# A change to a kernel

A Trainium2 kernel in Tile for eight cores. Each change is traced through the code before it is run; then its result is given, and at the end why.

## The reference

~~~python
import jax, jax.numpy as jnp
from jax import lax
import numpy as np
D_MODEL = 4096
BATCH = 1
SEQ = 512
DEPTH = 1
N_MIXERS = 2
HEAD_DIM = 64
N_Q_HEADS = D_MODEL // HEAD_DIM
N_KV_HEADS = N_Q_HEADS // 8
GROUP = N_Q_HEADS // N_KV_HEADS
ATTN_INNER = N_Q_HEADS * HEAD_DIM
KV_DIM = N_KV_HEADS * HEAD_DIM
ATTN_IN_COLS = 2 * ATTN_INNER + 2 * KV_DIM
WINDOW = 128
BLOCK = 128
CONV_INNER = D_MODEL
CONV_WIDTH = 31
CONV_IN_COLS = 3 * CONV_INNER
N_ATTN_LAYERS = (DEPTH + N_MIXERS - 1) // N_MIXERS
N_CONV_LAYERS = DEPTH // N_MIXERS
EPS = 1e-5
kernel_name = "hybrid_swa_sink_conformer_conv"
def rms_norm(x, g):
    xf = x.astype(jnp.float32)
    xf = xf * lax.rsqrt(jnp.mean(xf * xf, axis=-1, keepdims=True) + EPS)
    return (xf * g.astype(jnp.float32)).astype(x.dtype)
def layer_norm(x, g, b):
    xf = x.astype(jnp.float32)
    mu = jnp.mean(xf, axis=-1, keepdims=True)
    var = jnp.mean(jnp.square(xf - mu), axis=-1, keepdims=True)
    y = (xf - mu) * lax.rsqrt(var + EPS) * g.astype(jnp.float32) + b.astype(jnp.float32)
    return y.astype(x.dtype)
def banded_sink_attention(q, k, v, sinks):
    B, S = q.shape[0], q.shape[1]
    nb = S // BLOCK
    qb = q.reshape(B, nb, BLOCK, N_KV_HEADS, GROUP, HEAD_DIM)
    kb = k.reshape(B, nb, BLOCK, N_KV_HEADS, HEAD_DIM)
    vb = v.reshape(B, nb, BLOCK, N_KV_HEADS, HEAD_DIM)
    kk = jnp.concatenate([jnp.concatenate([jnp.zeros_like(kb[:, :1]), kb[:, :-1]], axis=1), kb], axis=2)
    vv = jnp.concatenate([jnp.concatenate([jnp.zeros_like(vb[:, :1]), vb[:, :-1]], axis=1), vb], axis=2)
    scale = HEAD_DIM ** -0.5
    s = jnp.einsum('bnqkgd,bnskd->bnkgqs', qb, kk).astype(jnp.float32) * scale
    qi = jnp.arange(BLOCK)[:, None]
    kj = jnp.arange(2 * BLOCK)[None, :]
    diff = BLOCK + qi - kj
    band = (diff >= 0) & (diff < WINDOW)
    valid_prev = (jnp.arange(nb)[:, None, None] > 0) | (kj >= BLOCK)[None]
    mask = band[None] & valid_prev
    s = jnp.where(mask[None, :, None, None], s, -jnp.inf)
    sink = sinks.astype(jnp.float32).reshape(N_KV_HEADS, GROUP)[None, None, :, :, None, None]
    m = jnp.maximum(jnp.max(s, axis=-1, keepdims=True), sink)
    e = jnp.exp(s - m)
    p = e / (jnp.sum(e, axis=-1, keepdims=True) + jnp.exp(sink - m))
    o = jnp.einsum('bnkgqs,bnskd->bnqkgd', p.astype(v.dtype), vv)
    return o.reshape(B, S, ATTN_INNER)
def attention_mixer(h, w_in, b_in, sinks, w_out, b_out):
    B, S, _ = h.shape
    proj = h @ w_in + b_in
    q, k, v, z = jnp.split(proj, [ATTN_INNER, ATTN_INNER + KV_DIM, ATTN_INNER + 2 * KV_DIM], axis=-1)
    q = q.reshape(B, S, N_Q_HEADS, HEAD_DIM)
    k = k.reshape(B, S, N_KV_HEADS, HEAD_DIM)
    v = v.reshape(B, S, N_KV_HEADS, HEAD_DIM)
    o = banded_sink_attention(q, k, v, sinks)
    return (o * jax.nn.silu(z)) @ w_out + b_out
def conformer_conv_mixer(h, w_in, b_in, dw_w, dw_b, ln_g, ln_b, w_out, b_out):
    proj = h @ w_in + b_in
    a, g, z = jnp.split(proj, 3, axis=-1)
    u = a * jax.nn.sigmoid(g)
    u = lax.conv_general_dilated(
        u, dw_w[:, None, :].astype(u.dtype), window_strides=(1,),
        padding=[(CONV_WIDTH - 1, 0)], dimension_numbers=('NWC', 'WIO', 'NWC'),
        feature_group_count=CONV_INNER) + dw_b
    u = jax.nn.silu(layer_norm(u, ln_g, ln_b))
    return (u * jax.nn.silu(z)) @ w_out + b_out
def setup_float32(seed: int = 0) -> dict:
    key = jax.random.key(0)
    ks = jax.random.split(key, 18)
    nrm = jax.random.normal
    NA, NC = N_ATTN_LAYERS, N_CONV_LAYERS
    return {
        "x": nrm(ks[0], (BATCH, SEQ, D_MODEL), jnp.float32),
        "norm_g": 1.0 + 0.01 * nrm(ks[1], (DEPTH, D_MODEL), jnp.float32),
        "attn_w_in": nrm(ks[2], (NA, D_MODEL, ATTN_IN_COLS), jnp.float32) * D_MODEL ** -0.5,
        "attn_b_in": 0.01 * nrm(ks[3], (NA, ATTN_IN_COLS), jnp.float32),
        "attn_sinks": 0.5 * nrm(ks[4], (NA, N_Q_HEADS), jnp.float32),
        "attn_w_out": nrm(ks[5], (NA, ATTN_INNER, D_MODEL), jnp.float32) * ATTN_INNER ** -0.5,
        "attn_b_out": 0.01 * nrm(ks[6], (NA, D_MODEL), jnp.float32),
        "conv_w_in": nrm(ks[7], (NC, D_MODEL, CONV_IN_COLS), jnp.float32) * D_MODEL ** -0.5,
        "conv_b_in": 0.01 * nrm(ks[8], (NC, CONV_IN_COLS), jnp.float32),
        "conv_dw_w": nrm(ks[9], (NC, CONV_WIDTH, CONV_INNER), jnp.float32) * CONV_WIDTH ** -0.5,
        "conv_dw_b": 0.01 * nrm(ks[10], (NC, CONV_INNER), jnp.float32),
        "conv_ln_g": 1.0 + 0.01 * nrm(ks[11], (NC, CONV_INNER), jnp.float32),
        "conv_ln_b": 0.01 * nrm(ks[12], (NC, CONV_INNER), jnp.float32),
        "conv_w_out": nrm(ks[13], (NC, CONV_INNER, D_MODEL), jnp.float32) * CONV_INNER ** -0.5,
        "conv_b_out": 0.01 * nrm(ks[14], (NC, D_MODEL), jnp.float32),
        "final_g": 1.0 + 0.01 * nrm(ks[15], (D_MODEL,), jnp.float32),
    }
def reference_float32(x, norm_g, attn_w_in, attn_b_in, attn_sinks, attn_w_out, attn_b_out,
              conv_w_in, conv_b_in, conv_dw_w, conv_dw_b, conv_ln_g, conv_ln_b,
              conv_w_out, conv_b_out, final_g):
    for i in range(DEPTH):
        h = rms_norm(x, norm_g[i])
        j = i // N_MIXERS
        if i % N_MIXERS == 0:
            x = x + attention_mixer(h, attn_w_in[j], attn_b_in[j], attn_sinks[j],
                                    attn_w_out[j], attn_b_out[j])
        else:
            x = x + conformer_conv_mixer(h, conv_w_in[j], conv_b_in[j], conv_dw_w[j], conv_dw_b[j],
                                         conv_ln_g[j], conv_ln_b[j], conv_w_out[j], conv_b_out[j])
    return rms_norm(x, final_g)
_drawn_inputs = setup_float32
def setup_float32(seed=0):
    import zlib
    import numpy as np
    out = dict(_drawn_inputs(seed))
    spreads = {}
    factors = {'norm_g': 8.0,
     'attn_b_in': 8.0,
     'attn_sinks': 64.0,
     'attn_b_out': 200.0,
     'final_g': 180.856}
    for name, (base, spread) in spreads.items():
        noise = np.random.default_rng([zlib.crc32(name.encode()), seed]).standard_normal(out[name].shape)
        drawn = base * np.exp(spread * noise) if base else spread * noise
        out[name] = __import__('jax').numpy.asarray(drawn.astype(out[name].dtype))
    for name, factor in factors.items():
        out[name] = (out[name] * factor).astype(out[name].dtype)
    return out
def setup_inputs():
    return {k: jnp.asarray(v).astype(jnp.bfloat16) for k, v in setup_float32(0).items()}
def reference(**inputs):
    out = reference_float32(**{k: v.astype(jnp.float32) for k, v in inputs.items()})
    return jax.tree.map(lambda v: v.astype(jnp.bfloat16), out)
~~~

## The kernel

This version passes the check below.

~~~python
from concourse import bass, mybir
from concourse.replica_groups import PhysicalAddress, get_dma_mask_from_physical, logical_to_physical_core_id
BF = mybir.dt.bfloat16
F16 = mybir.dt.float16
F32 = mybir.dt.float32
ALU = mybir.AluOpType
ACTF = mybir.ActivationFunctionType
AX = mybir.AxisListType
PSUM = bass.MemoryType.PSUM
ALL8 = ("core_a", "core_b", "hbm")
GROUPS = [list(range(8))]
EPS = 1e-5
D = 4096
NEG = -1.0e30
XSCALE = 2.0 ** -6
def _root_route(arm):
    first = arm.logical - arm.logical % 8
    root = PhysicalAddress.from_phys(logical_to_physical_core_id(first))
    masks = [get_dma_mask_from_physical(logical_to_physical_core_id(first + r), root.phys) for r in range(8)]
    return root, masks
def input_shard_spec():
    return {
        "attn_sinks": (None, ALL8),
        "attn_w_out": (None, None, ALL8),
        "attn_b_out": (None, ALL8),
        "final_g": (ALL8,),
    }
def kernel(tc, ins, outs):
    nc = tc.nc
    x = ins["x"][0]
    w_in = ins["attn_w_in"][0]
    b_in = ins["attn_b_in"][0]
    w_out = ins["attn_w_out"][0]
    b_out = ins["attn_b_out"]
    sinks = ins["attn_sinks"]
    norm_g = ins["norm_g"]
    final_g = ins["final_g"]
    out = outs[0]
    pid_act = nc.scalar.partition_id()
    wv = w_in.rearrange("(k p) c -> p k c", p=128)
    wo = w_out.rearrange("(k p) c -> p k c", p=128)
    from contextlib import ExitStack
    with ExitStack() as es:
        const = es.enter_context(tc.sbuf_pool(name="const", bufs=1))
        big = es.enter_context(tc.sbuf_pool(name="big", bufs=1))
        wpool = es.enter_context(tc.sbuf_pool(name="wpool", bufs=16))
        sqp = es.enter_context(tc.sbuf_pool(name="sqp", bufs=1))
        xgp = es.enter_context(tc.sbuf_pool(name="xgp", bufs=1))
        kvp = es.enter_context(tc.sbuf_pool(name="kvp", bufs=1))
        small = es.enter_context(tc.sbuf_pool(name="small", bufs=4))
        work = es.enter_context(tc.sbuf_pool(name="work", bufs=2))
        accp = es.enter_context(tc.psum_pool(name="accp", bufs=5))
        sp = es.enter_context(tc.psum_pool(name="sp", bufs=2))
        ptp = es.enter_context(tc.psum_pool(name="ptp", bufs=1))
        es.enter_context(tc.manual_schedule(engines={
            mybir.EngineType.PE, mybir.EngineType.SP, mybir.EngineType.Activation, mybir.EngineType.DVE}))
        warm = const.tile([128, 512], BF, name="warm")
        nc.vector.memset(warm[:], 0.0)
        warm_ps = ptp.tile([128, 512], F32, name="pt_ps")
        for _ in range(9):
            nc.tensor.matmul(warm_ps[:], lhsT=warm[:, 0:128], rhs=warm[:], start=True, stop=True)
        xg = xgp.tile([128, 32, 512], BF, name="xg", offset=0)
        wkv = kvp.tile([128, 32, 128], BF, name="wkv", offset=0)
        def load_kv(k0, k1, eng, pid):
            for j in range(2):
                eng.dma_start(wkv[:, k0:k1, 64 * j:64 * j + 64],
                              wv[:, k0:k1, bass.ds(pid * 64 + (4096 + 512 * j), 64)])
        def new_w():
            return wpool.tile([128, 4, 512], BF, name="w")
        def load_w(t, g, base, eng, pid, a=0, b=4):
            eng.dma_start(t[:, a:b, :], wv[:, 4 * g + a:4 * g + b, bass.ds(pid * 512 + base, 512)])
        wQ = [new_w() for _ in range(8)]
        load_w(wQ[0], 0, 0, nc.scalar, pid_act, 0, 2)
        load_kv(0, 4, nc.scalar, pid_act)
        load_w(wQ[0], 0, 0, nc.scalar, pid_act, 2, 4)
        load_w(wQ[1], 1, 0, nc.scalar, pid_act, 0, 2)
        load_kv(4, 8, nc.scalar, pid_act)
        load_w(wQ[1], 1, 0, nc.scalar, pid_act, 2, 4)
        gT_b = const.tile([128, 1, 32], BF, name="gT_b")
        gT = const.tile([128, 32], F32, name="gT")
        sq_acc = sqp.tile([128, 2, 512], F32, name="sq_acc", offset=0)
        nsq = 0
        adds = []
        kv_after = {2: (8, 12), 6: (12, 20), 20: (20, 32)}
        w_after = {2: (2,), 6: (3,), 16: (4,), 20: (5,), 28: (6, 7)}
        with tc.sbuf_pool(name="stage", bufs=4) as stage:
            for k0, k1 in [(0, 2), (2, 4), (4, 6), (6, 8)] + [(4 * i, 4 * i + 4) for i in range(2, 8)]:
                n = k1 - k0
                xt = stage.tile([128, 4, 512], BF, name="xt")
                nc.sync.dma_start_transpose(xt[:, 0:n, :], x[:, 128 * k0:128 * k1])
                if k0 == 0:
                    nc.sync.dma_start_transpose(gT_b[:], norm_g[0].rearrange("(k p) -> k p", p=128))
                    nc.vector.tensor_scalar(gT[:], gT_b[:, 0, :], XSCALE, None, ALU.mult)
                for k in range(k0, k1):
                    nc.vector.tensor_scalar(xg[:, k, :], xt[:, k - k0, :], gT[:, k:k + 1], None, ALU.mult)
                if k0 == 0:
                    nc.scalar.activation(sq_acc[:], xt[:, 0:2, :], ACTF.Square)
                else:
                    for a in range(0, n, 2):
                        sq = sqp.tile([128, 2, 512], F32, name=f"sq{nsq % 3}", offset=4096 * (1 + nsq % 3))
                        nsq += 1
                        nc.scalar.activation(sq[:], xt[:, a:a + 2, :], ACTF.Square)
                        adds.append(sq)
                if k0 >= 6:
                    for sq in adds:
                        nc.vector.tensor_tensor(sq_acc[:], sq_acc[:], sq[:], ALU.add)
                    adds = []
                if k0 == 12:
                    pid = nc.sync.partition_id()
                eng, eng_pid = (nc.scalar, pid_act) if k0 < 12 else (nc.sync, pid)
                if k0 in kv_after and k0 >= 12:
                    load_kv(*kv_after[k0], eng, eng_pid)
                for g in w_after.get(k0, ()):
                    load_w(wQ[g], g, 0, eng, eng_pid)
                if k0 in kv_after and k0 < 12:
                    load_kv(*kv_after[k0], eng, eng_pid)
        bq_b = const.tile([128, 9], BF, name="bq_b")
        bias = const.tile([128, 9], F32, name="bias")
        bv = b_in.rearrange("(c p) -> p c", p=128)
        with nc.allow_non_contiguous_dma("per-partition biases"):
            nc.sync.dma_start(bq_b[:, 0:4], bv[:, bass.ds(pid * 4, 4)])
            nc.sync.dma_start(bq_b[:, 4:8], bv[:, bass.ds(pid * 4 + 40, 4)])
            bk = b_in.unsqueeze(1)
            nc.sync.dma_start(bq_b[0:64, 8:9], bk[bass.ds(pid * 64 + 4096, 64), :])
            nc.sync.dma_start(bq_b[64:128, 8:9], bk[bass.ds(pid * 64 + 4608, 64), :])
        sink_b = const.tile([128, 8], BF, name="sink_b")
        nc.sync.dma_start(sink_b[:], sinks.broadcast_to([128, 8]))
        wZ = []
        for g in range(8):
            wZ.append(new_w())
            load_w(wZ[g], g, 5120, nc.sync, pid)
        attn = es.enter_context(tc.sbuf_pool(name="attn", bufs=2))
        ident_f = const.tile([128, 128], F32, name="ident_f")
        nc.gpsimd.memset(ident_f[:], 0.0)
        nc.gpsimd.affine_select(out=ident_f[:], in_=ident_f[:], compare_op=ALU.not_equal, fill=1.0, base=0,
                                pattern=[[-1, 128]], channel_multiplier=1)
        ident_b = const.tile([128, 128], BF, name="ident_b")
        nc.gpsimd.tensor_copy(ident_b[:], ident_f[:])
        tiny = const.tile([128, 1], F32, name="tiny")
        ones_b = const.tile([128, 128], BF, name="ones_b")
        nc.gpsimd.memset(ones_b[:], 1.0)
        eps_x = const.tile([128, 1], F32, name="eps_x")
        nc.gpsimd.memset(eps_x[:], EPS * XSCALE * XSCALE)
        eps_o = const.tile([128, 1], F32, name="eps_o")
        nc.gpsimd.memset(eps_o[:], EPS)
        mask = const.tile([128, 256], F32, name="mask")
        nc.gpsimd.memset(mask[:], 0.0)
        nc.gpsimd.affine_select(out=mask[:], in_=mask[:], compare_op=ALU.is_gt, fill=NEG, base=0,
                                pattern=[[1, 256]], channel_multiplier=-1)
        nc.gpsimd.affine_select(out=mask[:], in_=mask[:], compare_op=ALU.is_ge, fill=NEG, base=128,
                                pattern=[[-1, 256]], channel_multiplier=1)
        kz = const.tile([128, 2, 512], F16, name="kz")
        nc.gpsimd.memset(kz[:], 0.0)
        vt = const.tile([128, 4, 64], BF, name="vt")
        nc.gpsimd.tensor_copy(bias[:], bq_b[:])
        halfb = const.tile([128, 4], F32, name="halfb")
        nc.gpsimd.tensor_scalar(halfb[:], bias[:, 4:8], 0.5, None, ALU.mult)
        sink_f = const.tile([128, 8], F32, name="sink_f")
        nc.gpsimd.tensor_copy(sink_f[:], sink_b[:])
        accA = [accp.tile([128, 512], F32, name="acc") for _ in range(5)]
        def mm_a(c, k):
            w = wkv[:, k, :] if c == 0 else wQ[k // 4][:, k % 4, 128 * (c - 1):128 * c]
            nc.tensor.matmul(accA[c][:], lhsT=w, rhs=xg[:, k, :], start=(k == 0), stop=(k == 31))
        KSUM, KSEQ = 27, 28
        for k in range(KSUM):
            for c in (1, 2, 3, 4, 0):
                mm_a(c, k)
        nc.scalar.activation(tiny[:], eps_x[:], ACTF.Sqrt)
        sqh = work.tile([128, 512], BF, name="th")
        nc.vector.tensor_tensor(sqh[:], sq_acc[:, 0, :], sq_acc[:, 1, :], ALU.add)
        ssum_ps = ptp.tile([128, 512], F32, name="pt_ps")
        nc.tensor.matmul(ssum_ps[:], lhsT=ones_b[:], rhs=sqh[:], start=True, stop=True)
        std = work.tile([128, 512], F32, name="zb")
        nc.scalar.activation(std[:], ssum_ps[:], ACTF.Sqrt, bias=eps_x[:], scale=XSCALE * XSCALE / D)
        rstd_bc = const.tile([128, 512], F32, name="rstd_bc")
        nc.vector.reciprocal(rstd_bc[:], std[:])
        for k in range(KSUM, KSEQ):
            for c in (1, 2, 3, 4, 0):
                mm_a(c, k)
        for c in range(5):
            for k in range(KSEQ, 32):
                mm_a(c, k)
        qT = const.tile([128, 4, 512], F16, name="qT")
        kvT = const.tile([128, 512], BF, name="kvT")
        gate = const.tile([128, 4, 512], BF, name="gate")
        def scaled(ps):
            t = work.tile([128, 512], F32, name="t")
            nc.vector.tensor_tensor(t[:], ps[:], rstd_bc[:], ALU.mult)
            return t
        def evac_k():
            t = scaled(accA[0])
            nc.vector.tensor_scalar(kz[0:64, 0, :], t[0:64, :], bias[0:64, 8:9], None, ALU.add)
            nc.scalar.activation(kvT[:], t[:], ACTF.Identity, bias=bias[:, 8:9])
            nc.vector.tensor_copy(kz[64:128, 1, :], kz[0:64, 0, :])
        def evac_v():
            nc.sync.dma_start_transpose(vt[:], kvT[64:128, :])
        def evac_q(c):
            t = scaled(accA[1 + c])
            nc.scalar.activation(qT[:, c, :], t[:], ACTF.Identity, bias=bias[:, c:c + 1])
        z_ps, o_ps, att = {}, {}, {}
        def z_mm(c, k):
            if k == 0:
                z_ps[c] = accp.tile([128, 512], F32, name="acc")
            nc.tensor.matmul(z_ps[c][:], lhsT=wZ[k // 4][:, k % 4, 128 * c:128 * c + 128], rhs=xg[:, k, :],
                             start=(k == 0), stop=(k == 31))
        zt = {}
        def z_act(c):
            t = scaled(z_ps[c])
            th = work.tile([128, 512], BF, name="th")
            nc.scalar.activation(th[:], t[:], ACTF.Tanh, bias=halfb[:, c:c + 1], scale=0.5)
            zb = work.tile([128, 512], F32, name="zb")
            nc.scalar.activation(zb[:], t[:], ACTF.Identity, bias=halfb[:, c:c + 1], scale=0.5)
            zt[c] = th, zb
        def z_gate(c):
            th, zb = zt[c]
            nc.vector.scalar_tensor_tensor(gate[:, c, :], th[:], 1.0, zb[:], ALU.add, ALU.mult)
        def scores(c, i):
            if i == 0:
                m = small.tile([128, 4, 2], F32, name="m")
                s_sb = attn.tile([128, 4, 2, 256], F32, name="s_sb")
                att[c] = m, s_sb
            m, s_sb = att[c]
            w = 128 if i == 0 else 256
            s_ps = sp.tile([128, 2, 256], F32, name="s_ps")
            nc.tensor.matmul(s_ps[:, :, 0:w], lhsT=qT[:, c, 128 * i:128 * i + 128],
                             rhs=kz[:, :, 128 * (i + 1) - w:128 * (i + 1)], start=True, stop=True)
            for h in range(2):
                nc.vector.tensor_tensor_reduce(
                    out=s_sb[:, i, h, 0:w], in0=s_ps[:, h, 0:w], in1=mask[:, 256 - w:256], scale=0.125,
                    scalar=sink_f[:, 2 * c + h:2 * c + h + 1], op0=ALU.add, op1=ALU.max, accum_out=m[:, i, h:h + 1])
        def maxima(c):
            m, s_sb = att[c]
            nm = small.tile([128, 4, 2], F32, name="nm")
            nc.vector.tensor_scalar(nm[:], m[:], -1.0, None, ALU.mult)
            es_ = small.tile([128, 4, 2], F32, name="es")
            nc.vector.tensor_tensor(es_[:], nm[:], sink_f[:, 2 * c:2 * c + 2].unsqueeze(1).broadcast_to([128, 4, 2]), ALU.add)
            nc.scalar.activation(es_[:], es_[:], ACTF.Exp)
            den = small.tile([128, 4, 2], F32, name="den")
            rd = small.tile([128, 4, 2], F32, name="rd")
            p = attn.tile([128, 2, 4, 256], BF, name="p")
            att[c] = p, s_sb, nm, den, es_, rd, []
        def exps(c, h):
            p, s_sb, nm, den, *_ = att[c]
            for i in range(4):
                w = 128 if i == 0 else 256
                nc.scalar.activation(p[:, h, i, 256 - w:256], s_sb[:, i, h, 0:w], ACTF.Exp, bias=nm[:, i, h:h + 1],
                                     accum_out=den[:, i, h:h + 1])
        def normed(c, h):
            p, _, _, den, es_, rd, _ = att[c]
            nc.vector.tensor_tensor(rd[:, :, h], den[:, :, h], es_[:, :, h], ALU.add)
            nc.vector.reciprocal(rd[:, :, h], rd[:, :, h])
            for i in range(4):
                w = 128 if i == 0 else 256
                nc.vector.tensor_scalar(p[:, h, i, 256 - w:256], p[:, h, i, 256 - w:256], rd[:, i, h:h + 1], None, ALU.mult)
        def transposed(c, h):
            p, *_, pts = att[c]
            pt = attn.tile([128, 7, 128], BF, name=f"pt{h}")
            flat = p[:, h, :, :].rearrange("p i k -> p (i k)")
            nc.sync.dma_start_transpose(pt[:], flat[:, 128:1024])
            pts.append(pt)
        def weighted(*pairs):
            for c in pairs:
                *_, pts = att[c]
                o_ps[c] = accp.tile([128, 512], F32, name="acc")
                for i in range(4):
                    for kb in range(max(i - 1, 0), i + 1):
                        n = 0 if i == 0 else 2 * i - 1 + (kb - i + 1)
                        for h in range(2):
                            nc.tensor.matmul(o_ps[c][64 * h:64 * h + 64, 128 * i:128 * i + 128], lhsT=vt[:, kb, :],
                                             rhs=pts[h][:, n, :], start=(kb == max(i - 1, 0)), stop=(kb == i))
        every = [big.tile([128, 8, 1024], BF, name="every0"), sqp.tile([128, 8, 1024], BF, name="every1", offset=0)]
        mine = [big.tile([128, 1024], BF, name=f"mine{i}") for i in range(2)]
        def gated(c):
            nc.vector.tensor_tensor(mine[c // 2][:, 512 * (c % 2):512 * (c % 2) + 512], o_ps[c][:], gate[:, c, :], ALU.mult)
        def exchange(i):
            with tc.collective(replica_groups=GROUPS, shared_outs=[every[i][:]], sems=1) as cc:
                (recv,) = cc.sems
                inc = cc.remote_dma_broadcast_einops(every[i][:], mine[i][:], remote_sem=recv, repeat="R p f -> S p R f")
                cc.wait_inc(recv, inc, acquire=[every[i][:]])
        resid_b = const.tile([128, 3, 512], BF, name="resid_b")
        nc.sync.dma_start(resid_b[:], x[0:384, :].rearrange("(t p) c -> p t c", p=128)[:, :, bass.ds(pid * 512, 512)])
        resid_c = const.tile([128, 2, 256], BF, name="resid_c")
        for h in range(2):
            nc.sync.dma_start(resid_c[64 * h:64 * h + 64, :, :], x[384:512, :].rearrange("(u p) c -> p u c", p=64)[
                :, :, bass.ds(pid * 512 + 256 * h, 256)])
        bo_b = const.tile([128, 512], BF, name="bo_b")
        nc.sync.dma_start(bo_b[:], b_out.broadcast_to([128, 512]))
        fg_b = const.tile([128, 512], BF, name="fg_b")
        nc.sync.dma_start(fg_b[:], final_g[:].unsqueeze(0).broadcast_to([128, 512]))
        wO = []
        def load_wo(a, b):
            for r in range(a, b):
                t = wpool.tile([128, 4, 512], BF, name="w")
                nc.sync.dma_start(t[:], wo[:, 4 * r:4 * r + 4, :])
                wO.append(t)
        plan = {}
        def at(pos, fn, *args):
            plan.setdefault(pos, []).append((fn, args))
        evac_k()
        evac_q(0)
        at(5, evac_q, 1)
        at(9, evac_v)
        for i in range(4):
            at(6 + 3 * i, scores, 0, i)
        for c, top in enumerate((16, 40, 66, 92)):
            at(top, maxima, c)
            at(top + 1, exps, c, 0)
            at(top + 1, exps, c, 1)
            at(top + 8, normed, c, 0)
            at(top + 14, normed, c, 1)
            if c < 3:
                for i, off in enumerate((2, 4, 7, 11)):
                    at(top + off, scores, c + 1, i)
            if c < 2:
                at(top + 12, evac_q, c + 2)
            if c < 2:
                at(top + 9, transposed, c, 0)
                at(top + 18, transposed, c, 1)
            end = 78
            if c == 1:
                at(end, weighted, 0, 1)
            at(32 * c + 33 if c < 3 else 128, z_act, c)
            at((47, 73, 110, 128)[c], z_gate, c)
            if c == 1:
                at(end + 2, gated, 0)
                at(end + 2, gated, 1)
        at(81, exchange, 0)
        for n, (c, h) in enumerate(((2, 0), (2, 1), (3, 0), (3, 1))):
            at((82, 84, 102, 110)[n], transposed, c, h)
        at(0, load_wo, 0, 2)
        at(40, load_wo, 2, 4)
        at(68, load_wo, 4, 8)
        for n in range(129):
            for fn, args in plan.pop(n, ()):
                fn(*args)
            if n < 128:
                z_mm(n // 32, n % 32)
        assert not plan
        resid = kvp.tile([128, 3, 512], F32, name="resid", offset=0)
        for t in range(3):
            nc.gpsimd.tensor_tensor(resid[:, t, :], resid_b[:, t, :], bo_b[:], ALU.add)
        resid_h = kvp.tile([128, 2, 256], F32, name="resid_h", offset=6144)
        fg_h = const.tile([128, 256], BF, name="fg_h")
        for h in range(2):
            ps, cs = slice(64 * h, 64 * h + 64), slice(256 * h, 256 * h + 256)
            nc.gpsimd.tensor_copy(fg_h[ps, :], fg_b[ps, cs])
            for u in range(2):
                nc.gpsimd.tensor_tensor(resid_h[ps, u, :], resid_c[ps, u, :], bo_b[ps, cs], ALU.add)
        def out_mm(t, s, r):
            for j in range(2):
                nc.tensor.matmul(accO[t][:], lhsT=every[s][:, r, 512 * j + 128 * t:512 * j + 128 * t + 128],
                                 rhs=wO[r][:, 2 * s + j, :], start=(s == 0 and r == 0 and j == 0),
                                 stop=(s == 1 and r == 7 and j == 1))
        def out_mm_half(u, s):
            for r in range(8):
                for j in range(2):
                    for h in range(2):
                        nc.tensor.matmul(
                            acc_h[u][64 * h:64 * h + 64, 0:256],
                            lhsT=every[s][:, r, 512 * j + 384 + 64 * u:512 * j + 448 + 64 * u],
                            rhs=wO[r][:, 2 * s + j, 256 * h:256 * h + 256],
                            start=(s == 0 and r == 0 and j == 0), stop=(s == 1 and r == 7 and j == 1))
        accO = [accp.tile([128, 512], F32, name="acc")]
        for r in range(6):
            out_mm(0, 0, r)
        weighted(2, 3)
        gated(2)
        gated(3)
        exchange(1)
        acc_h = [accp.tile([128, 512], F32, name="acc"),
                 sp.tile([128, 2, 256], F32, name="s_ps").rearrange("p a b -> p (a b)")]
        for u in range(2):
            out_mm_half(u, 0)
        for r in range(6, 8):
            out_mm(0, 0, r)
        accO.append(accp.tile([128, 512], F32, name="acc"))
        accO.append(sp.tile([128, 2, 256], F32, name="s_ps").rearrange("p a b -> p (a b)"))
        for t in (1, 2):
            for r in range(8):
                out_mm(t, 0, r)
        words = (256, 256, 256, 128, 128)
        got = [xgp.tile([128, 8, w + 1], F32, name=f"got{t}", offset=8224 * min(t, 3) + 4128 * (t == 4))
               for t, w in enumerate(words)]
        for t in range(5):
            nc.gpsimd.memset(got[t][:, 1:8, :], 0.0)
        nc.scalar.activation(tiny[:], eps_o[:], ACTF.Sqrt)
        cc = es.enter_context(tc.collective(replica_groups=GROUPS, shared_outs=[g[:] for g in got], sems=5))
        cc.wait_entry_barrier(synchronizes=[])
        def produce(t):
            w = words[t]
            if t < 3:
                for r in range(8):
                    out_mm(t, 1, r)
                prod, add, gain = accO[t][:], resid[:, t, :], fg_b[:]
            else:
                out_mm_half(t - 3, 1)
                prod, add, gain = acc_h[t - 3][:, 0:256], resid_h[:, t - 3, :], fg_h[:]
            res = work.tile([128, 512], F32, name="t")[:, 0:2 * w]
            nc.vector.tensor_tensor(res, prod, add, ALU.add)
            send = got[t][:, 0, :]
            sqo = work.tile([128, 512], BF, name="th")
            nc.scalar.activation(sqo[:, 0:2 * w], res, ACTF.Square, accum_out=send[:, w:w + 1])
            nc.vector.tensor_tensor(send[:, 0:w].bitcast(BF), res, gain, ALU.mult)
            for arm in tc.SwitchCoreId([mybir.EngineType.Pool], n=128):
                root, masks = _root_route(arm)
                rank = arm.logical % 8
                if rank == 0:
                    cc.wait_inc(cc.sems[t], sum(m.bit_count() for m in masks[1:]), acquire=[got[t][:, 1:8, :]])
                else:
                    cc.remote_dma(got[t][:, rank, :], send, remote_sem=cc.sems[t], pid=root.pnc,
                                  routing_id=root.rid, dma_engine_mask=masks[rank])
        def normalise(t):
            w = words[t]
            ss = small.tile([128, 1], F32, name="ss")
            nc.vector.tensor_reduce(ss[:], got[t][:, :, w:w + 1].rearrange("p r o -> p (r o)"), AX.X, ALU.add)
            if t >= 3:
                both = small.tile([128, 1], F32, name="both")
                for h in range(2):
                    nc.vector.tensor_tensor(both[64 * h:64 * h + 64, :], ss[64 * h:64 * h + 64, :],
                                            ss[64 - 64 * h:128 - 64 * h, :], ALU.add)
                ss = both
            sd = small.tile([128, 1], F32, name="sd")
            nc.scalar.activation(sd[:], ss[:], ACTF.Sqrt, bias=eps_o[:], scale=1.0 / D)
            rs = small.tile([128, 1], F32, name="rs")
            nc.vector.reciprocal(rs[:], sd[:])
            gb = got[t][:].bitcast(BF)
            for a, b in ((0, 1), (1, 3), (3, 6)) if t < 3 else ((0, 3), (3, 6)):
                nc.vector.tensor_scalar(gb[:, a:b, 0:2 * w], gb[:, a:b, 0:2 * w], rs[:], None, ALU.mult)
            nc.scalar.activation(gb[:, 6:8, 0:2 * w], gb[:, 6:8, 0:2 * w], ACTF.Copy, scale=rs[:])
            for arm in tc.SwitchCoreId([mybir.EngineType.SP], n=128):
                if arm.logical % 8 == 0:
                    if t < 3:
                        rows = out[0, 128 * t:128 * t + 128, :].rearrange("p (r c) -> p r c", r=8)
                        for a, b in ((0, 1), (1, 3), (3, 8)):
                            nc.sync.dma_start(rows[:, a:b, :], gb[:, a:b, 0:512])
                    else:
                        rows = out[0, 64 * t + 192:64 * t + 256, :].rearrange("p (r c) -> p r c", r=8)
                        for h in range(2):
                            nc.sync.dma_start(rows[:, :, 256 * h:256 * h + 256], gb[64 * h:64 * h + 64, :, 0:256])
        for step, t in ((produce, 0), (produce, 1), (normalise, 0), (produce, 2), (normalise, 1), (produce, 3),
                        (produce, 4), (normalise, 2), (normalise, 3), (normalise, 4)):
            step(t)
~~~

## The check

Each version is built for the chip and then run in the instruction-level simulator with its race detector on. The run must end, and the outputs must be finite and agree with the reference within bounds. A version can fail by a data race, a semaphore race, a deadlock, NaN or inf, wrong values, a read of memory that it has not written, or a refusal by the build. The simulator fills memory that was never written with NaN and refuses most reads of bytes that still belong to an earlier tile. Tile gives a tile its slot at its first write; tiles of one tag take their slots in the order in which the code first writes them, while other ready work may be reordered; a deadlock over slots is found when the kernel is built.

## Change 1, to the kernel above

~~~diff
--- before.py
+++ after.py
@@ -59,7 +59,7 @@
         warm_ps = ptp.tile([128, 512], F32, name="pt_ps")
         for _ in range(9):
             nc.tensor.matmul(warm_ps[:], lhsT=warm[:, 0:128], rhs=warm[:], start=True, stop=True)
-        xg = xgp.tile([128, 32, 512], BF, name="xg", offset=0)
+        xg = xgp.tile([128, 32, 512], F16, name="xg", offset=0)
         wkv = kvp.tile([128, 32, 128], BF, name="wkv", offset=0)
         def load_kv(k0, k1, eng, pid):
             for j in range(2):
@@ -149,8 +149,7 @@
                                 pattern=[[1, 256]], channel_multiplier=-1)
         nc.gpsimd.affine_select(out=mask[:], in_=mask[:], compare_op=ALU.is_ge, fill=NEG, base=128,
                                 pattern=[[-1, 256]], channel_multiplier=1)
-        kz = const.tile([128, 2, 512], F16, name="kz")
-        nc.gpsimd.memset(kz[:], 0.0)
+        kz = const.tile([128, 512], F16, name="kz")
         vt = const.tile([128, 4, 64], BF, name="vt")
         nc.gpsimd.tensor_copy(bias[:], bq_b[:])
         halfb = const.tile([128, 4], F32, name="halfb")
@@ -189,9 +188,9 @@
             return t
         def evac_k():
             t = scaled(accA[0])
-            nc.vector.tensor_scalar(kz[0:64, 0, :], t[0:64, :], bias[0:64, 8:9], None, ALU.add)
+            nc.vector.tensor_scalar(kz[0:64, :], t[0:64, :], bias[0:64, 8:9], None, ALU.add)
             nc.scalar.activation(kvT[:], t[:], ACTF.Identity, bias=bias[:, 8:9])
-            nc.vector.tensor_copy(kz[64:128, 1, :], kz[0:64, 0, :])
+            nc.vector.tensor_copy(kz[64:128, :], kz[0:64, :])
         def evac_v():
             nc.sync.dma_start_transpose(vt[:], kvT[64:128, :])
         def evac_q(c):
@@ -214,20 +213,24 @@
         def z_gate(c):
             th, zb = zt[c]
             nc.vector.scalar_tensor_tensor(gate[:, c, :], th[:], 1.0, zb[:], ALU.add, ALU.mult)
-        def scores(c, i):
-            if i == 0:
+        def scores(c, half):
+            if half == 0:
                 m = small.tile([128, 4, 2], F32, name="m")
                 s_sb = attn.tile([128, 4, 2, 256], F32, name="s_sb")
                 att[c] = m, s_sb
             m, s_sb = att[c]
-            w = 128 if i == 0 else 256
-            s_ps = sp.tile([128, 2, 256], F32, name="s_ps")
-            nc.tensor.matmul(s_ps[:, :, 0:w], lhsT=qT[:, c, 128 * i:128 * i + 128],
-                             rhs=kz[:, :, 128 * (i + 1) - w:128 * (i + 1)], start=True, stop=True)
+            s_ps = [sp.tile([128, 2, 256], F32, name="s_ps") for _ in range(2)]
+            blocks = [(i, 128 if i == 0 else 256) for i in (2 * half, 2 * half + 1)]
+            for i, w in blocks:
+                for h in range(2):
+                    ps = slice(64 * h, 64 * h + 64)
+                    nc.tensor.matmul(s_ps[h][:, i % 2, 0:w], lhsT=qT[ps, c, 128 * i:128 * i + 128],
+                                     rhs=kz[ps, 128 * (i + 1) - w:128 * (i + 1)], start=True, stop=True)
             for h in range(2):
-                nc.vector.tensor_tensor_reduce(
-                    out=s_sb[:, i, h, 0:w], in0=s_ps[:, h, 0:w], in1=mask[:, 256 - w:256], scale=0.125,
-                    scalar=sink_f[:, 2 * c + h:2 * c + h + 1], op0=ALU.add, op1=ALU.max, accum_out=m[:, i, h:h + 1])
+                for i, w in blocks:
+                    nc.vector.tensor_tensor_reduce(
+                        out=s_sb[:, i, h, 0:w], in0=s_ps[h][:, i % 2, 0:w], in1=mask[:, 256 - w:256], scale=0.125,
+                        scalar=sink_f[:, 2 * c + h:2 * c + h + 1], op0=ALU.add, op1=ALU.max, accum_out=m[:, i, h:h + 1])
         def maxima(c):
             m, s_sb = att[c]
             nm = small.tile([128, 4, 2], F32, name="nm")
@@ -300,8 +303,8 @@
         evac_q(0)
         at(5, evac_q, 1)
         at(9, evac_v)
-        for i in range(4):
-            at(6 + 3 * i, scores, 0, i)
+        at(7, scores, 0, 0)
+        at(13, scores, 0, 1)
         for c, top in enumerate((16, 40, 66, 92)):
             at(top, maxima, c)
             at(top + 1, exps, c, 0)
@@ -309,8 +312,8 @@
             at(top + 8, normed, c, 0)
             at(top + 14, normed, c, 1)
             if c < 3:
-                for i, off in enumerate((2, 4, 7, 11)):
-                    at(top + off, scores, c + 1, i)
+                at(top + 3, scores, c + 1, 0)
+                at(top + 10, scores, c + 1, 1)
             if c < 2:
                 at(top + 12, evac_q, c + 2)
             if c < 2:
~~~

### Trace

**Step 1. Hunks in order.**
- H1: `xg` goes from BF to F16. The shape [128, 32, 512] and offset 0 in `xgp` stay.
- H2: `kz` goes from [128, 2, 512] to [128, 512] F16. The gpsimd memset is removed.
- H3: `evac_k` writes `kz[0:64, :]`, then copies it to `kz[64:128, :]`.
- H4: `scores(c, half)` takes two `s_ps` tiles (pool `sp`, bufs=2), one per h. It issues four K=64 matmuls and four `tensor_tensor_reduce`.
- H5: `scores` for c=0 is planned at 7 and 13.
- H6: later pairs are planned at top+3 and top+10.

**Step 2. xg bytes and writer.** An element stays 2 bytes, so `xg` remains 32·512·2 = 32768 bytes per partition, and the `got` tiles laid over `xgp` later see the same extent. The writer is `nc.vector.tensor_scalar(xg[:, k, :], xt[...], gT[:, k:k + 1], None, ALU.mult)`, with BF in, F16 out and an F32 pointer scalar. VectorE computes in fp32 and converts, and both operands are in SBUF, so the operand is legal. Does F16 overflow? `norm_g` is about 8 and XSCALE is 1/64, so the factor is about 0.125 and |x| near 5 gives about 0.6. A value of x near 1e-3 gives 1.25e-4, still above the F16 normal limit of about 6e-5; smaller ones lose only negligible absolute precision. Range is no fault, and F16 has more mantissa bits than BF.

**Step 3. Mixed operands on TensorE.** `nc.tensor.matmul(accA[c][:], lhsT=w, rhs=xg[:, k, :], ...)` now has a BF stationary operand and an F16 moving one; `z_mm` is the same with `wZ`. Does the build require equal dtypes? Stationary and moving operands are loaded by separate instructions, LDWEIGHTS and MATMUL, and accumulation is fp32. Both are 2-byte non-fp32 types. The Trainium skill does not say whether a bf16/fp16 pair is refused; no printed line forbids it. This remains the only open legality question. The scale is consistent: `std` is sqrt(XSCALE²·ms + EPS·XSCALE²), and `rstd_bc` undoes the factor 1/64.

**Step 4. kz without the memset.** Does any read reach bytes never written? `kz[0:64, :]` is written in all 512 columns by `tensor_scalar`, and `kz[64:128, :]` in all 512 by `tensor_copy`. Together they cover all 128 partitions. The zeros served the earlier block form, in which one K=128 matmul computed both heads; the new matmuls read only `kz[ps, ...]`, so no zero is needed. The copy has one SBUF input, so the two-input quadrant rule does not apply. It reads what the preceding DVE instruction wrote; VectorE order alone does not make that safe, but Tile tracks the read-after-write and places the wait. The `kz` allocation shrinks by 1024 bytes.

**Step 5. Matmul operands by hand.** half=0 gives blocks (0, 128) and (1, 256).
- i=0, h=0: lhsT `qT[0:64, c, 0:128]`, rhs `kz[0:64, 0:128]`, output `s_ps[0][:, 0, 0:128]`.
- i=0, h=1: partitions 64:128 on both operands, output `s_ps[1][:, 0, 0:128]`.
- i=1: rhs columns 0:256, output `s_ps[h][:, 1, 0:256]`.
- half=1, i=3: rhs columns 256:512, qT columns 384:512, output slot 3 % 2 = 1.

Start partitions 0 and 64 are legal row-tile positions, and both operands agree. The output has 128 partitions and at most 256 columns inside one 2 KiB bank. Chunk c holds heads 2c and 2c+1 in partitions 0:64 and 64:128, matching `sink_f[:, 2 * c + h...]`. Both copies of K hold the core's one KV head, so the products equal the former ones.

**Step 6. Row tiles and banks.** Can the two row tiles write one bank at once? The PSUM page of the Trainium skill warns that different row tiles into one bank × quadrant collide, and that queue order does not protect them. In one call h=0 always writes the bank of `s_ps[0]` and h=1 that of `s_ps[1]`. Each tile fills one bank (2·256·4 = 2048 bytes), and two live tiles are distinct. Between calls, even with swapped slots, the new first write waits for the old tile's DVE reads, which follow its matmuls. No two row tiles meet in a bank.

**Step 7. Two starts in one bank.** The matmul for the odd block has `start=True` and clears the written-bits of its whole bank. Does the even block suffer? Each group is a single matmul, already complete. The same page states that only bits are cleared and the data stay readable. Columns 0:w and 256:256+w are disjoint, so both survive.

**Step 8. DVE against PE.** All four matmuls are emitted before the four reduces. The read of `s_ps[0][:, 0, 0:w]` could overlap the PE writing `s_ps[0][:, 1, ...]` only if same-bank ordering were absent; Tile serialises two engines on one bank within a tensor, and that write comes earlier in code. A DVE read of bank 0 beside a PE write of bank 1 touches different banks. Each reduce has one PSUM tensor input, with `mask` in SBUF.

**Step 9. Slots of `sp`.** Each call takes both slots. Call (0, 0) at position 7 fills them; call (0, 1) at 13 waits on PE for the four reduces of the first. Those reduces wait only for earlier work, so no cycle forms. After the eighth call, at 76, `acc_h[1]` and `accO[2]` take the two slots; the last `s_ps` readers are DVE reduces already queued. Tag order follows code order.

**Step 10. Plan positions.** Scores run at 7, 13; 19, 26; 43, 50; 69, 76. Maxima are at 16, 40, 66, 92, each after its second half. `evac_q` runs before the loop, then at 5, 28 and 52, each before scores of its chunk at 7, 19, 43, 69. Half 0 creates `m` and `s_sb`, and half 1 fills i=2, 3. All eight `m[:, i, h]` and every `s_sb` region that `exps` reads are written. `s_sb` has two buffers: that of c+2 at 43 or 69 follows `exps(c)` at 17 or 41, so it frees.

**Step 11. Weighing.** Values, banks, slots and initialisation all close. The remaining doubt is a builder refusal of the BF/F16 pair in Step 3, which no printed line supports. The riskiest new access is the pair of row-tiled writes, closed by `s_ps = [sp.tile([128, 2, 256], F32, name="s_ps") for _ in range(2)]` with `s_ps[h]`, one bank per row tile. The forecast is a pass.

Verdict before the run: it passes the check (chance of passing: 88 in 100).

### Result

The version passed the check.

## Why change 1 passed

A near version gave wrong values:

~~~text
AssertionError: relative error 2.393305e-02 > 2e-2
assert 0.023933052683735002 < 0.02
~~~

From that version to this one (the hunks that bear on the fault; 4 others are left out):

~~~diff
--- before.py
+++ after.py
@@ -2,4 +2,5 @@
 from concourse.replica_groups import PhysicalAddress, get_dma_mask_from_physical, logical_to_physical_core_id
 BF = mybir.dt.bfloat16
+F16 = mybir.dt.float16
 F32 = mybir.dt.float32
 ALU = mybir.AluOpType
@@ -59,5 +60,5 @@
         for _ in range(9):
             nc.tensor.matmul(warm_ps[:], lhsT=warm[:, 0:128], rhs=warm[:], start=True, stop=True)
-        xg = xgp.tile([128, 32, 512], BF, name="xg", offset=0)
+        xg = xgp.tile([128, 32, 512], F16, name="xg", offset=0)
         wkv = kvp.tile([128, 32, 128], BF, name="wkv", offset=0)
         def load_kv(k0, k1, eng, pid):
@@ -149,6 +150,5 @@
         nc.gpsimd.affine_select(out=mask[:], in_=mask[:], compare_op=ALU.is_ge, fill=NEG, base=128,
                                 pattern=[[-1, 256]], channel_multiplier=1)
-        kz = const.tile([128, 2, 512], BF, name="kz")
-        nc.gpsimd.memset(kz[:], 0.0)
+        kz = const.tile([128, 512], F16, name="kz")
         vt = const.tile([128, 4, 64], BF, name="vt")
         nc.gpsimd.tensor_copy(bias[:], bq_b[:])
@@ -180,5 +180,5 @@
             for k in range(KSEQ, 32):
                 mm_a(c, k)
-        qT = const.tile([128, 4, 512], BF, name="qT")
+        qT = const.tile([128, 4, 512], F16, name="qT")
         kvT = const.tile([128, 512], BF, name="kvT")
         gate = const.tile([128, 4, 512], BF, name="gate")
~~~

The easiest place to break is the precision ahead of the softmax, because the check closes at 2e-2. The lines that hold are `kz = const.tile([128, 512], F16, name="kz")` and `qT = const.tile([128, 4, 512], F16, name="qT")`, with `xg` now F16 as well.

`norm_g` carries a factor of 8 and `attn_w_in` a scale of D_MODEL ** -0.5, so q and k have a spread near 8. The 64-term product times 0.125 then spreads near 64. `Exp` turns an absolute error in such a logit into a relative error of the weight. Half a unit is at most 2^-8 of a value in bfloat16 and 2^-11 in float16, eight times finer, and values near 8 sit far inside float16's range.

The near version has BF for `xg`, `kz` and `qT`. Its message, `relative error 2.393305e-02 > 2e-2`, is a finite near miss, which fits rounding. The starting kernel passed with `xg` in BF but `kz` and `qT` in F16, so those two likely carry most of the excess; their separate shares are not run.

The rule comes from the code's scales, the formats and the message. The row-tiled writes hold separately through `s_ps[h]`, one bank per row tile.

On a chip. No chip run of this version is shown, and a pass in the simulator leaves that open.

The trace in hindsight. Step 2 came nearest, with "F16 has more mantissa bits than BF", but it weighed only the range of `xg`. No step asked how rounding of `qT` and `kz` reaches the logits, and Step 11 named the row-tiled writes as the riskiest place, so the margin that the near version missed was not traced.



Recounted: `xg` 32·512·2 = 32768 bytes, `kz` smaller by 1024 bytes, eight `scores` calls at 7, 13, 19, 26, 43, 50, 69, 76. The result settles the doubt of Step 3: the build accepts a BF stationary operand beside an F16 moving one. Step 3 had left that open without a rule.

To carry over. When a change touches the dtype of tensors feeding a softmax, estimate the logit spread from the input scales and multiply it by the format's rounding step, against the check's bound; range alone does not settle it.
